# Two-layer transformer: gated linear attention, latent attention, MLPs and adaptive normalization

A Trainium2 kernel in raw Bass, and a series of changes to it. Each change is traced through the code, then its result is given.

The kernel runs a gated linear attention layer and a latent attention layer, each followed by an MLP, on activations kept as eight tiles of 128 partitions by 1024 tokens. Most operands are split into a rounded high part and a low remainder, and PE adds three products per tile in PSUM: ACT makes most of the high parts, Pool or DVE the low ones. Weights arrive in units through two alternating slots; `w_loaded`, `hi_ready`, `lo_ready` and `unit_done` pass each slot from DMA to ACT, Pool and PE. The linear attention loops over 4 heads with a 16-chunk scan, and the latent attention runs 16 heads in which each head's steps also prepare the next. There is no automatic scheduling: every order between engines comes from a semaphore count, with loop waits written as a multiple of the trip index plus a constant.

## The inputs

The reference program's inputs, by name, type and shape:

~~~text
x: float32 [1, 1024, 1024]
c: float32 [1, 1024]
positions: int32 [1, 1024]
ada_w: float32 [2, 1024, 6144]
ada_b: float32 [2, 6144]
norm_pre_g: float32 [2, 2, 1024]
norm_post_g: float32 [2, 2, 1024]
gla_w_in: float32 [1, 1024, 3088]
gla_w_gate_up: float32 [1, 16, 512]
gla_b_gate: float32 [1, 512]
gla_head_g: float32 [1, 256]
gla_w_out: float32 [1, 1024, 1024]
mla_w_in: float32 [1, 1024, 672]
mla_q_norm_g: float32 [1, 384]
mla_w_uq: float32 [1, 384, 1536]
mla_kv_norm_g: float32 [1, 256]
mla_w_ukv: float32 [1, 256, 2048]
mla_w_out: float32 [1, 1024, 1024]
gdn_w_in: float32 [0, 1024, 6176]
gdn_conv_w: float32 [0, 4, 4096]
gdn_a_log: float32 [0, 16]
gdn_dt_bias: float32 [0, 16]
gdn_norm_g: float32 [0, 128]
gdn_w_out: float32 [0, 2048, 1024]
mlp_w_up: float32 [2, 1024, 4096]
mlp_w_down: float32 [2, 4096, 1024]
~~~

## The kernel

This version passes the check below. Parts that the changes do not touch are left out, as marked.

~~~python
from contextlib import ExitStack
import concourse.bass as bass
from concourse import mybir
F32 = mybir.dt.float32
F32R = mybir.dt.float32r
I32 = mybir.dt.int32
ACT = mybir.ActivationFunctionType
ALU = mybir.AluOpType
AX = mybir.AxisListType.X
ds = bass.ds
P = 128
D = 1024
S = 1024
DEPTH = 2
HALF = 512
KT = D // P
CHUNK = 64
EPS = 1e-6
GLA_HEADS, GLA_DK, GLA_DV, GLA_RANK, GLA_TEMP = 4, 128, 256, 16, 16.0
NCH = S // CHUNK
MLA_HEADS, NOPE, ROPE, MLA_V, Q_RANK, KV_RANK = 16, 64, 32, 64, 384, 256
QT, KVT = Q_RANK // P, KV_RANK // P
THETA = 10000.0
D_FF = 4 * D
FB = 256
NFB = D_FF // FB
GLA_PER_HEAD = 6
U_GLR = 0
U_GLA = 1
U_GLA_OUT = U_GLA + GLA_PER_HEAD * GLA_HEADS
U_MLP0 = U_GLA_OUT + KT
MLP_UNITS = 2 * D * D_FF // (P * 1024)
U_MLA_IN = U_MLP0 + MLP_UNITS
MLA_IN_UNITS = QT + KVT + 1
U_MLA = U_MLA_IN + MLA_IN_UNITS
U_MLA_OUT = U_MLA + MLA_HEADS
U_MLP1 = U_MLA_OUT + KT
UNITS = U_MLP1 + MLP_UNITS
N_ADA = DEPTH * 6 * KT
C_PRE = N_ADA
C_POST = C_PRE + 2 * DEPTH * KT
C_BGATE = C_POST + 2 * DEPTH * KT
C_HEADG = C_BGATE + GLA_HEADS
C_QG = C_HEADG + GLA_DV // P
C_KVG = C_QG + QT
C_FREQ = C_KVG + KVT
C_SIGN = C_FREQ + 1
NCOL = C_SIGN + 1
ADA_FIRST = 2 * KT
PI = 3.1415925
TWO_PI = (6.28125, 1.9350051879882812e-03, 3.019916050561733e-07)
ROUND = 1.5 * 2.0 ** 23
class Steps:
    def __init__(self, eng, sem):
        self.eng, self.sem, self.base, self.k, self.per, self.i = eng, sem, 0, 0, 0, None
    def mark(self, ins):
        self.k += 1
        ins.then_inc(self.sem, 1)
        return self.at()
    def at(self):
        return self.base + self.k + (self.i * self.per if self.i is not None else 0)
    def link(self, ins):
        self.eng.wait_ge(self.sem, self.mark(ins))
    def enter(self, i, per):
        self.base, self.k, self.i, self.per = self.base + self.k, 0, i, per
    def leave(self, trips):
        assert self.k == self.per, f"{self.k} steps in a loop said to have {self.per}"
        self.base, self.k, self.i = self.base + self.per * trips, 0, None
def build(nc, x_in, units, ada, cols, cond_in, gate_up, pos_in, x_mid, sums_dram, out):
    ctx = ExitStack()
    AC = V = None
    with ctx:
        def sem(name):
            return ctx.enter_context(nc.semaphore(name))
        base = (nc.sbuf_base + 31) // 32 * 32
        KB = 1024
        def at(name, off, shape, dt=F32):
            return nc.alloc_sbuf_tensor_at(name, shape, dt, offset=base + off)
        X, WR, A, H, Y, T, M = 0, 32 * KB, 56 * KB, 120 * KB, 152 * KB, 184 * KB, 192 * KB
        C = 204 * KB
# ... lines 81 to 156 left out
        psum = ctx.enter_context(nc.psum_tensor("psum", [P, 8, HALF], F32))
        def ps(bank, c0=0, c1=HALF, r0=0, r1=P):
            return psum[r0:r1, bank, c0:c1]
        def pair(b, r0=0, r1=P):
            return psum[r0:r1, b:b + 2, :].rearrange("p a b -> p (a b)")
        def f(rounded):
            return rounded.bitcast(F32)
        def hs(half):
            return slice(half * HALF, (half + 1) * HALF)
        def blk(k):
            return slice(k * P, (k + 1) * P)
        def wait(eng, s, n):
            if not isinstance(n, int) or n > 0:
                eng.wait_ge(s, n)
# ... lines 171 to 186 left out
            def __init__(self, name):
                self.squared = sem(f"{name}_squared")
                self.summed = sem(f"{name}_summed")
                self.rstd = sem(f"{name}_rstd")
        class Pre:
            def __init__(self, name):
                self.value = sem(f"{name}_value")
                self.hi = sem(f"{name}_hi")
                self.lo = sem(f"{name}_lo")
        NX = [Norm(f"norm_x{n}") for n in range(4)]
        NY = [Norm(f"norm_y{n}") for n in range(4)]
        PRE = [Pre(f"pre{n}") for n in range(4)]
# ... lines 199 to 201 left out
        ITEMS = [(half, k) for half in range(2) for k in range(KT)]
        def sub(n):
            b = n * 3 * KT
            return b, b + KT, b + 2 * KT
        def act_w(act, j, u):
            if not isinstance(u, int) or u < UNITS:
                wait(act, unit_done, u - 1)
                act.wait_ge(w_loaded[j], (u - j) * 8 + 16)
                act.activation(w_hi[j][:], w_raw[j][:], ACT.Copy).then_inc(hi_ready, 1)
        def pool_w(pool, j, u):
            if not isinstance(u, int) or u < UNITS:
                pool.wait_ge(hi_ready, u + 1)
                pool.tensor_tensor(w_lo[j][:], w_raw[j][:], f(w_hi[j][:]), ALU.subtract).then_inc(lo_ready, 1)
        def pool_units(pool, u, n):
            with pool.Fori(0, n // 2) as i:
                for d in range(2):
                    pool_w(pool, (u + d) % 2, i * 2 + (u + d + 2))
        def dve_ada(dve, V, j, a, buf):
            V.link(dve.scalar_tensor_tensor(out=buf, in0=buf, scalar=1.0, in1=cond[:], op0=ALU.mult,
                                            op1=ALU.mult, accum_out=acc[:, j:j + 1]))
            dve.tensor_tensor(mod[:, ds(a, 1)], acc[:, j:j + 1], col[:, ds(a, 1)], ALU.add).then_inc(ada_done, 1)
        def dve_ada_ring(dve, V, j, a):
            dve.wait_ge(ada_loaded[j], (a - ADA_FIRST - j) * 8 + 16)
            dve_ada(dve, V, j, a, ada_raw[j][:])
        def act_ada_load(act, j, a):
            if not isinstance(a, int) or a < N_ADA:
                if not isinstance(a, int) or a >= ADA_FIRST + 2:
                    act.wait_ge(ada_done, a - 1)
                act.dma_start(ada_raw[j][:], ada[ds(a, 1)].rearrange("a p n -> p (a n)")).then_inc(ada_loaded[j], 16)
        def act_squares(act, nm, src, items, ring):
            for n, (half, k) in enumerate(items):
                wait(act, nm.summed, n - len(ring) + 1)
                act.activation(ring[n % len(ring)][:], src[:, k, hs(half)], ACT.Square).then_inc(nm.squared, 1)
        def act_rstd(act, nm, half, bank, dst, width, seen):
            act.wait_ge(nm.summed, seen)
            AC.link(act.activation(dst[:, hs(half)], ps(bank), ACT.Ln, bias=eps[:], scale=1.0 / width))
            act.activation(dst[:, hs(half)], dst[:, hs(half)], ACT.Exp, scale=-0.5).then_inc(nm.rstd, 1)
        def pe_sums(pe, nm, items, ring, bank, first, last):
            for n, (half, k) in enumerate(items):
                pe.wait_ge(nm.squared, n + 1)
                pe.matmul(ps(bank + half), ones[:], ring[n % len(ring)][:], start=(k == first),
                          stop=(k == last)).then_inc(nm.summed, 1)
        def pe_bridge(pe, n, post, pre):
            if post:
                pe.wait_ge(*Y_DONE[n])
                pe_sums(pe, NY[n], ITEMS, sq, 4, 0, KT - 1)
            if pre:
                pe_sums(pe, NX[pre - 1], ITEMS, sq, 6, 0, KT - 1)
        def act_bridge(act, n, post, pre):
# ... lines 251 to 255 left out
            if pre:
                m = pre - 1
                for idx, (half, k) in enumerate(ITEMS):
                    if post:
                        act.wait_ge(x_new[n], idx + 1)
                    wait(act, NX[m].summed, idx - 3)
                    act.activation(sq[idx % 4][:], x[:, k, hs(half)], ACT.Square).then_inc(NX[m].squared, 1)
                for half in range(2):
# ... lines 264 to 267 left out
        def dve_bridge(dve, n, post, pre):
            if post:
# ... lines 270 to 272 left out
                for idx, (half, k) in enumerate(ITEMS):
                    if k == 0:
                        dve.wait_ge(NY[n].rstd, half + 1)
                    V.link(dve.scalar_tensor_tensor(out=nt[idx % 2][:], in0=y[:, k, hs(half)],
                                                    scalar=mod[:, gate + k:gate + k + 1],
# ... lines 278 to 280 left out
            if pre:
                m = pre - 1
                shift, scale, _ = sub(m)
                for idx, (half, k) in enumerate(ITEMS):
                    if k == 0:
                        dve.wait_ge(NX[m].rstd, half + 1)
                    wait(dve, PRE[m].lo, idx - 3)
                    V.link(dve.scalar_tensor_tensor(out=nv[idx % 4][:], in0=x[:, k, hs(half)],
                                                    scalar=mod[:, scale + k:scale + k + 1],
# ... lines 290 to 292 left out
        def pool_pre(pool, m):
            for idx, (half, k) in enumerate(ITEMS):
                pool.wait_ge(PRE[m].hi, idx + 1)
                pool.tensor_tensor(a_lo[:, k, hs(half)], nv[idx % 4][:], f(a_hi[:, k, hs(half)]),
                                   ALU.subtract).then_inc(PRE[m].lo, 1)
# ... lines 298 to 306 left out
        def pe_unit(pe, j, u, bank, between=None):
            pe.wait_ge(lo_ready, u + 1)
            n = 0
            for k in range(KT):
                for p, (w, a) in enumerate(((w_hi, a_hi), (w_hi, a_lo), (w_lo, a_hi))):
                    for half in range(2):
                        last = pe.matmul(ps(bank + half), w[j][:, blk(k)], a[:, k, hs(half)],
                                         start=(k == 0 and p == 0), stop=(k == KT - 1 and p == 2))
                        n += 1
                        if between and n % 3 == 0:
                            between(n // 3 - 1)
            last.then_inc(unit_done, 1)
        out_free = [sem(f"out_bank_free{n}") for n in range(2)]
        def pe_out(pe, n, u0):
            pe.sem_inc(out_free[n], 2)
            with pe.Fori(0, KT // 2) as i:
                for d in range(2):
                    pe.wait_ge(out_free[n], i * 2 + (d + 1))
                    pe_unit(pe, (u0 + d) % 2, i * 2 + (u0 + d), 2 * d)
        def act_out(act, n, u0, adas):
            with act.Fori(0, KT // 2) as i:
                for d in range(2):
                    j, u = (u0 + d) % 2, i * 2 + (u0 + d)
                    act_w(act, j, u + 2)
                    if adas:
                        act_ada_load(act, (ADA_OUT + d + 1) % 2, i * 2 + (ADA_OUT + d + 1))
                    act.wait_ge(unit_done, u + 1)
                    act.wait_ge(consts, 5)
                    act.activation(y[:, ds(i * 2 + d, 1), :].rearrange("p a n -> p (a n)"), pair(2 * d),
                                   ACT.Copy).then_inc(out_free[n], 1)
        ADA_OUT = ADA_FIRST + GLA_PER_HEAD * GLA_HEADS
        def dve_out_adas(dve):
            with dve.Fori(0, KT // 2) as i:
                V.enter(i, 2)
                for d in range(2):
                    dve_ada_ring(dve, V, (ADA_OUT + d) % 2, i * 2 + (ADA_OUT + d))
                V.leave(KT // 2)
# ... lines 344 to 360 left out
        def plus(i, step, c):
            return c if i is None else i * step + c
        def pe_mlp(pe, m, u0):
            def run(kind, b, par, n, i):
                for d in range(2):
                    j, u = (u0 + n + d) % 2, plus(i, 8, u0 + n + d)
                    if kind == "up":
                        wait(pe, up_value[m], plus(i, 4, 2 * b + d - 1))
                        pe_unit(pe, j, u, 2 * d)
                        continue
                    pe.wait_ge(lo_ready, u + 1)
                    pe.wait_ge(up_lo[m], plus(i, 4, 2 * b + 2))
                    for q in range(4):
                        bank = 4 + 2 * (q % 2)
                        wait(pe, down_free[m], plus(i, 16, 8 * b + 4 * d + q + 1))
                        for k in range(2):
                            for p, (w, a) in enumerate(((w_hi, hid_hi), (w_hi, hid_lo), (w_lo, hid_hi))):
# ... lines 378 to 386 left out
        def act_mlp(act, m, u0, adas):
            def run(kind, b, par, n, i):
                for d in range(2):
# ... lines 390 to 395 left out
                    if kind == "up":
                        act.wait_ge(unit_done, u + 1)
                        wait(act, up_lo[m], plus(i, 4, 2 * b + d - 1))
                        act.activation(relu[d][:], pair(2 * d), ACT.Relu).then_inc(relu_ready[m], 1)
                        act.wait_ge(up_value[m], plus(i, 4, 2 * b + d + 1))
# ... lines 401 to 431 left out
        ADA_AT = {("up", 0, 0): (A1, 2), ("up", 1, 1): (A1 + 2, 2), ("down", 0, 0): (A1 + 4, 2),
                  ("up", 2, 0): (A1 + 6, 2), ("up", NFB - 1, 1): (A1 + 44, 2), ("down", NFB - 2, 0): (A1 + 46, 2)}
        gw_ready, gate_sum, gate_ln, gate_cum, decay_ready, kend = (sem(f"gla_{s}") for s in (
            "gate_weights", "gate_sum", "gate_ln", "gate_cum", "decay", "k_end"))
        a_ev, q_hi_s, q_lo_s = sem("gla_evacuated"), sem("gla_q_hi"), sem("gla_q_lo")
        tok_sum, tok_hi_s, tok_lo_s = sem("gla_transposed"), sem("gla_tok_hi"), sem("gla_tok_lo")
        kv_sum, st_new, st_hi_s, st_lo_s, o_sum, o_ev = (sem(f"gla_{s}") for s in (
            "kv_sum", "state", "state_hi", "state_lo", "o_sum", "o_evacuated"))
        o_normed, o_hi_s, o_lo_s = sem("gla_o_normed"), sem("gla_o_hi"), sem("gla_o_lo")
        NG = Norm("gla_head")
        QSCALE = GLA_DK ** -0.5
        def pe_gla(pe):
            pe_unit(pe, U_GLR % 2, U_GLR, 4)
            with pe.Fori(0, GLA_HEADS) as i:
                def u(d):
                    return (U_GLA + d) % 2, i * GLA_PER_HEAD + (U_GLA + d)
                pe.wait_ge(gw_ready, i + 1)
                pe.wait_ge(a_ev, i * 4 + 1)
                pe.wait_ge(NG.rstd, i * 2)
                for half in range(2):
                    last = pe.matmul(ps(4 + half), gate_w[:], glr[:, hs(half)], start=True, stop=True)
                last.then_inc(gate_sum, 1)
                pe.wait_ge(a_ev, i * 4)
                pe_unit(pe, *u(0), 0)
                pe.wait_ge(a_ev, i * 4 + 1)
                pe_unit(pe, *u(1), 2)
                pe.wait_ge(kend, i + 1)
                pe_unit(pe, *u(2), 0)
                pe.wait_ge(a_ev, i * 4 + 2)
                pe_unit(pe, *u(3), 2)
                pe.wait_ge(a_ev, i * 4 + 3)
                pe.wait_ge(o_ev, i * 4)
                for t in range(8):
                    if t >= 2:
                        pe.wait_ge(tok_lo_s, i * 8 + (t - 1))
                    for c, src in enumerate((g_k[:, blk(t)], g_v[:, 0, blk(t)], g_v[:, 1, blk(t)])):
                        last = pe.transpose(ps(6 + t % 2, c * P, c * P + P), src, ident[:])
                    last.then_inc(tok_sum, 1)
                pe_unit(pe, *u(4), 0)
                def kv(n):
                    t, r = n // 2, slice(64 * (n % 2), 64 * (n % 2) + 64)
                    if n >= 2:
                        pe.wait_ge(st_new, i * NCH + (n - 1))
                    for p, (k_, v_) in enumerate(((tok_hi, tok_hi), (tok_hi, tok_lo), (tok_lo, tok_hi))):
                        last = pe.matmul(ps(4 + n % 2, 0, GLA_DV), k_[r, t, 0:P], v_[r, t, P:384],
                                         start=(p == 0), stop=(p == 2))
                    last.then_inc(kv_sum, 1)
                def read(m):
                    pe.wait_ge(st_lo_s, i * NCH + (m + 1))
                    if m % 4 == 0 and m >= 8:
                        pe.wait_ge(o_ev, i * 4 + (m // 4 - 1))
                    cs = slice(m * CHUNK, (m + 1) * CHUNK)
                    for dt in range(2):
                        c0 = dt * 256 + (m % 4) * CHUNK
                        for p, (s_, q_) in enumerate(((st_hi, g_hi), (st_hi, g_lo), (st_lo, g_hi))):
                            last = pe.matmul(ps(6 + (m // 4) % 2, c0, c0 + CHUNK), s_[m % 2][:, blk(dt)],
                                             q_[:, cs], start=(p == 0), stop=(p == 2))
                    last.then_inc(o_sum, 1)
                def scan(n):
                    kv(n)
                    if n:
                        read(n - 1)
                pe.wait_ge(q_lo_s, i + 1)
                pe.wait_ge(tok_lo_s, i * 8 + 8)
                pe_unit(pe, *u(5), 2, between=scan)
                read(NCH - 1)
                for half in range(2):
                    pe.wait_ge(NG.squared, i * 4 + (half * 2 + 2))
                    for dt in range(2):
                        last = pe.matmul(ps(4 + half), ones[:], g_v[:, dt, hs(half)], start=(dt == 0), stop=(dt == 1))
                    last.then_inc(NG.summed, 1)
            pe.wait_ge(o_lo_s, KT)
        def act_gla(act):
            act_w(act, U_GLR % 2, U_GLR + 2)
            act.wait_ge(unit_done, U_GLR + 1)
            act.activation(glr[:], pair(4, 0, GLA_RANK), ACT.Copy).then_inc(a_ev, 1)
            with act.Fori(0, GLA_HEADS) as i:
                AC.enter(i, 2 + 2)
                def unit(d):
                    act_w(act, (U_GLA + d) % 2, i * GLA_PER_HEAD + (U_GLA + d + 2))
                    act_ada_load(act, (ADA_FIRST + d + 1) % 2, i * GLA_PER_HEAD + (ADA_FIRST + d + 1))
                    act.wait_ge(unit_done, i * GLA_PER_HEAD + (U_GLA + d + 1))
                act.wait_ge(gate_sum, i + 1)
                AC.link(act.activation(g_t1[:], pair(4), ACT.Abs, bias=gla_b[:]))
                AC.link(act.activation(g_t1[:], g_t1[:], ACT.Exp, scale=-1.0))
                act.activation(g_t1[:], g_t1[:], ACT.Ln, bias=ones[:, 0:1]).then_inc(gate_ln, 1)
                act.wait_ge(gate_cum, i + 1)
                act.activation(g_t2[:], g_t2[:], ACT.Exp, scale=1.0 / GLA_TEMP).then_inc(decay_ready, 1)
                act.activation(dec[:], g_t1[:].rearrange("p (n l) -> p n l", l=CHUNK)[:, :, CHUNK - 1],
                               ACT.Exp, scale=1.0 / GLA_TEMP).then_inc(decay_ready, 1)
                unit(0)
                for dt in range(2):
                    unit(1 + dt)
                    act.activation(g_v[:, dt, :], pair(2 - 2 * dt), ACT.Copy).then_inc(a_ev, 1)
                unit(3)
                act.activation(g_hi[:], pair(2), ACT.Copy, scale=QSCALE).then_inc(q_hi_s, 1)
# ... lines 528 to 530 left out
                unit(4)
                act.activation(g_r[:, 0, :], pair(0), ACT.Silu).then_inc(a_ev, 1)
                def leave(g):
                    act.wait_ge(o_sum, i * NCH + (4 * g + 4))
                    act.activation(g_v[:, :, 256 * g:256 * g + 256], ps(6 + g % 2).rearrange("p (a l) -> p a l", a=2),
                                   ACT.Square).then_inc(NG.squared, 1)
                    act.activation(o_all[:, ds(i * 2, 2), 256 * g:256 * g + 256],
                                   ps(6 + g % 2).rearrange("p (a l) -> p a l", a=2), ACT.Copy).then_inc(o_ev, 1)
                for n in range(NCH):
                    act.wait_ge(st_new, i * NCH + (n + 1))
# ... lines 541 to 546 left out
                unit(5)
                act.activation(g_r[:, 1, :], pair(2), ACT.Silu).then_inc(a_ev, 1)
                for half in range(2):
                    act.wait_ge(NG.summed, i * 2 + (half + 1))
                    AC.link(act.activation(g_t2[:, hs(half)], ps(4 + half), ACT.Ln, bias=eps[:], scale=1.0 / GLA_DV))
                    act.activation(g_t2[:, hs(half)], g_t2[:, hs(half)], ACT.Exp, scale=-0.5).then_inc(NG.rstd, 1)
                AC.leave(GLA_HEADS)
            for k in range(KT):
# ... lines 555 to 558 left out
        def dve_gla(dve):
            with dve.Fori(0, GLA_HEADS) as i:
                V.enter(i, 1 + 1 + NCH + 1 + 4 + GLA_PER_HEAD)
                def ada_col(d):
                    dve_ada_ring(dve, V, (ADA_FIRST + d) % 2, i * GLA_PER_HEAD + (ADA_FIRST + d))
# ... lines 564 to 601 left out
                                             op1=ALU.add).then_inc(st_new, 1)
                state(0)
                for n in range(NCH):
                    dve.wait_ge(st_hi_s, i * NCH + (n + 1))
                    if n >= 2:
                        dve.wait_ge(o_sum, i * NCH + (n - 1))
                    dve.tensor_tensor(st_lo[n % 2][:], st[n % 2][:], f(st_hi[n % 2][:]), ALU.subtract).then_inc(st_lo_s, 1)
                    if n + 1 < NCH:
                        state(n + 1)
                ada_col(5)
                dve.wait_ge(a_ev, i * 4 + 5)
                for half in range(2):
                    dve.wait_ge(NG.rstd, i * 2 + (half + 1))
                    for dt in range(2):
                        o = o_all[:, ds(i * 2 + dt, 1), hs(half)].rearrange("p a n -> p (a n)")
                        V.link(dve.scalar_tensor_tensor(out=o, in0=o, scalar=col[:, C_HEADG + dt:C_HEADG + dt + 1],
                                                        in1=g_t2[:, hs(half)], op0=ALU.mult, op1=ALU.mult))
                        dve.tensor_tensor(o, o, g_r[:, dt, hs(half)], ALU.mult).then_inc(o_normed, 1)
                V.leave(GLA_HEADS)
            for k in range(KT):
                dve.wait_ge(o_hi_s, k + 1)
                dve.tensor_tensor(a_lo[:, k, :], o_all[:, k, :], f(a_hi[:, k, :]), ALU.subtract).then_inc(o_lo_s, 1)
        NQ, NKV = Norm("mla_q"), Norm("mla_kv")
        ang_s, sin_s, tables = sem("rope_angles"), sem("rope_sines"), sem("rope_tables")
        pos_loaded, ident_s = sem("positions_loaded"), sem("identity_rounded")
        c_ev, kr_s, c_val, c_hi_s, c_lo_s = (sem(f"mla_{s}") for s in ("c_evacuated", "k_rope", "c_value", "c_hi", "c_lo"))
        fixed_s, pad_s = sem("mla_shared_rows"), sem("mla_pads")
        sc_sum, p_exp, p_hi_s, p_lo_s, pv_done = (sem(f"mla_{s}") for s in (
            "scores", "p_exp", "p_hi", "p_lo", "pv_done"))
        prep, qf_s, rp_s, qhi_s, qlo_s, khi_s, klo_s, vf_s = (sem(f"mla_{s}") for s in (
            "projected", "q_copied", "q_roped", "q_hi", "q_lo", "k_hi", "k_lo", "v_copied"))
        vt_sum, vhi_s, vlo_s, mx_sum, mx_used, mx_s, row_sum, row_s = (sem(f"mla_{s}") for s in (
            "v_transposed", "v_hi", "v_lo", "max_scores", "max_read", "max", "max_rows", "max_row_set"))
        sums_back = sem("mla_sums_back")
        o_out, sums_kept = sem("mla_o_evacuated"), [sem(f"mla_sums_kept{j}") for j in range(2)]
        sel_s, rec_s, bc_sum, on_s, oh_s, ol_s = (sem(f"mla_{s}") for s in (
            "selector", "reciprocals", "reciprocals_spread", "o_normed", "o_hi", "o_lo"))
        SM = (NOPE + ROPE) ** -0.5
        R0, R1, R2 = NOPE, NOPE + ROPE, NOPE + 2 * ROPE
        DT = NOPE + ROPE
        QI = [(half, k) for half in range(2) for k in range(QT)]
        KI = [(half, k) for half in range(2) for k in range(QT, QT + KVT)]
        BLOCKS = [(half, j, max(P * j, HALF * half), HALF * (half + 1)) for half in range(2) for j in range(4 * half + 4)]
        NB = len(BLOCKS)
        def pe_mla_in(pe):
            for m in range(MLA_IN_UNITS):
                u = U_MLA_IN + m
                wait(pe, c_ev, m - 1)
                pe_unit(pe, u % 2, u, 2 * (m % 2))
            pe_sums(pe, NQ, QI, c_sq, 4, 0, QT - 1)
            pe_sums(pe, NKV, KI, c_sq, 6, QT, QT + KVT - 1)
        def act_mla_in(act):
            act.wait_ge(PRE[2].lo, 2 * KT)
            act.dma_start(x_mid, x[:]).then_inc(x_spilled, 16)
            act.dma_start(pos_i[R0:R1], pos_in).then_inc(pos_loaded, 16)
            act.wait_ge(ada_done, N_ADA)
            act.activation(ident_r[:], ident[:], ACT.Copy).then_inc(ident_s, 1)
            act.wait_ge(ang_s, 1)
            act.activation(sin_t[R0:R1], ang[R0:R1], ACT.Sin).then_inc(sin_s, 1)
            AC.link(act.activation(turns[R0:R1], ang[R0:R1], ACT.Abs))
            act.activation(cos_t[R0:R1], turns[R0:R1], ACT.Sin, bias=halfpi[R0:R1], scale=-1.0).then_inc(sin_s, 1)
            act.wait_ge(x_spilled, 16)
            for m in range(MLA_IN_UNITS):
                u = U_MLA_IN + m
                act_w(act, u % 2, u + 2)
                act.wait_ge(unit_done, u + 1)
                if m < MLA_IN_UNITS - 1:
                    act.activation(c_f[:, m, :], pair(2 * (m % 2)), ACT.Copy).then_inc(c_ev, 1)
            act.wait_ge(c_ev, MLA_IN_UNITS - 1)
            act_squares(act, NQ, c_f, QI, c_sq)
            act.wait_ge(NQ.summed, len(QI))
            act_squares(act, NKV, c_f, KI, c_sq)
            for half in range(2):
                act_rstd(act, NQ, half, 4 + half, rstd_q, Q_RANK, QT * (half + 1))
            for half in range(2):
                act_rstd(act, NKV, half, 6 + half, rstd_kv, KV_RANK, KVT * (half + 1))
            for m in range(QT + KVT):
                act.wait_ge(c_val, m + 1)
                act.activation(c_hi[:, m, :], c_f[:, m, :], ACT.Copy).then_inc(c_hi_s, 1)
            act.wait_ge(kr_s, 1)
            for j in range(2):
                act.activation(k_hi[j][R0:R1], krope[R0:R1], ACT.Copy).then_inc(fixed_s, 1)
        def dve_mla_in(dve):
            dve.wait_ge(pos_loaded, 16)
            F, G = slice(R0, R1), col[R0:R1, C_FREQ:C_FREQ + 1]
# ... lines 687 to 705 left out
            for m in range(QT + KVT):
                r = (rstd_q if m < QT else rstd_kv)
                dve.wait_ge(NQ.rstd if m < QT else NKV.rstd, 2)
                dve.scalar_tensor_tensor(out=c_f[:, m, :], in0=c_f[:, m, :], scalar=col[:, C_QG + m:C_QG + m + 1],
                                         in1=r[:], op0=ALU.mult, op1=ALU.mult).then_inc(c_val, 1)
# ... lines 711 to 716 left out
        def pool_pads(pool):
            pool.wait_ge(unit_done, U_MLA_IN + MLA_IN_UNITS)
            pool.wait_ge(lo_ready, U_MLA + 2)
            n = 0
            for j in range(2):
                c = MLA_V * (1 - j)
                for t, v in ((k_hi[j][DT:DT + 1], -1.0), (k_lo[j][DT:DT + 1], 0.0), (q_lo[j][DT:DT + 1], 0.0),
                             (v_lo[j][:, :, c:c + 64], 0.0), (v_hi[j][:, :, c + 1:c + 64], 0.0),
                             (v_hi[j][:, :, c:c + 1], 1.0)):
                    wait(pool, pad_s, n)
                    pool.memset(f(t), v).then_inc(pad_s, 1)
                    n += 1
            pool.wait_ge(pad_s, n)
        def pe_prep(pe, s, h, j, i):
            def c(k, d=0):
                return plus(i, 2 * k, k * h + d)
            if s < 4:
                kind, half = s // 2, s % 2
                if s == 0:
                    pe.wait_ge(lo_ready, plus(i, 2, U_MLA + h + 1))
                if kind == 0:
                    wait(pe, mx_used, c(8))
                else:
                    wait(pe, row_s, c(1))
                tiles = range(QT) if kind == 0 else range(QT, QT + KVT)
                for t in tiles:
                    for p, (w, a) in enumerate(((w_hi, c_hi), (w_hi, c_lo), (w_lo, c_hi))):
                        last = pe.matmul(ps(4 + s), w[(U_MLA + j) % 2][:, blk(t)], a[:, t, hs(half)],
                                         start=(t == tiles[0] and p == 0), stop=(t == tiles[-1] and p == 2))
                last.then_inc(prep if s < 3 else unit_done, 1)
            elif s == 5:
                for t in range(8):
                    last = pe.transpose(ps(4, 64 * t, 64 * t + 64), v_f[64:128, blk(t)], ident[64:128, 64:128])
                last.then_inc(vt_sum, 1)
            elif 6 <= s < 10:
                if s == 6:
                    pe.wait_ge(qhi_s, c(2, 2))
                    pe.wait_ge(klo_s, c(2, 2))
                    pe.wait_ge(fixed_s, 2)
                for t in (2 * (s - 6), 2 * (s - 6) + 1):
                    if t == 1:
                        pe.wait_ge(vlo_s, c(1, 1))
                    if t >= 2:
                        pe.wait_ge(mx_used, c(8, t - 1))
                    b = 6 - 2 * (t % 2)
                    for k0 in range(0, P * (t + 1), HALF):
                        k1 = min(k0 + HALF, P * (t + 1))
                        last = pe.matmul(ps(b + k0 // HALF, 0, k1 - k0), q_hi[j][0:R1, blk(t)], k_hi[j][0:R1, k0:k1],
                                         start=True, stop=True)
                    last.then_inc(mx_sum, 1)
            elif s == 12:
                pe.wait_ge(mx_s, c(1, 1))
                for t in range(8):
                    last = pe.matmul(ps(6 + t // 4, P * (t % 4), P * (t % 4) + P),
                                     mx_r[:, t:t + 1].to_broadcast([P, P]), ident_r[:], start=True, stop=True)
                last.then_inc(row_sum, 1)
        def projected(eng, s, h, i):
            if s < 3:
                eng.wait_ge(prep, plus(i, 6, 3 * h + s + 1))
            else:
                eng.wait_ge(unit_done, plus(i, 2, U_MLA + h + 1))
        def act_prep(act, s, h, j, i):
            def c(k, d=0):
                return plus(i, 2 * k, k * h + d)
            if s < 4:
                kind, half = s // 2, s % 2
                projected(act, s, h, i)
                if kind == 0:
                    wait(act, qlo_s, c(2, half - 1))
                    act.activation(q_f[0:R0, hs(half)], ps(4 + s, r1=R0), ACT.Copy).then_inc(qf_s, 1)
                else:
                    act.activation(k_hi[j][0:R0, hs(half)], ps(4 + s, r1=R0), ACT.Copy).then_inc(khi_s, 1)
                    act.activation(v_f[R0:P, hs(half)], ps(4 + s, r0=R0), ACT.Copy).then_inc(vf_s, 1)
            elif s == 4:
                for half in range(2):
                    act.wait_ge(rp_s, c(2, half + 1))
                    act.wait_ge(qf_s, c(2, half + 1))
                    act.activation(q_hi[j][0:R1, hs(half)], q_f[0:R1, hs(half)], ACT.Copy).then_inc(qhi_s, 1)
                act_w(act, (U_MLA + j) % 2, plus(i, 2, U_MLA + h + 2))
            elif s == 5:
                act.wait_ge(vt_sum, c(1, 1))
                act.activation(v_hi[j][:, :, 64 * j:64 * j + 64], ps(4).rearrange("p (t c) -> p t c", c=64),
                               ACT.Copy).then_inc(vhi_s, 1)
            elif s == 12:
                act.wait_ge(row_sum, c(1, 1))
                act.activation(q_hi[j][DT:DT + 1], pair(6, DT, DT + 1), ACT.Copy).then_inc(row_s, 1)
        def dve_prep(dve, s, h, j, i):
            def c(k, d=0):
                return plus(i, 2 * k, k * h + d)
            if s < 2:
                projected(dve, s, h, i)
                V.link(dve.tensor_tensor(q_f[R0:R1, hs(s)], ps(4 + s, r0=R0, r1=R1), cos_t[R0:R1, hs(s)], ALU.mult))
                V.link(dve.tensor_tensor(rope_t[R0:R1], ps(4 + s, r0=R1, r1=R2), sin_t[R0:R1, hs(s)], ALU.mult))
                dve.tensor_tensor(q_f[R0:R1, hs(s)], q_f[R0:R1, hs(s)], rope_t[R0:R1], ALU.add).then_inc(rp_s, 1)
                dve.wait_ge(rp_s, c(2, s + 1))
            elif s < 4:
                half = s % 2
                dve.wait_ge(khi_s, c(2, half + 1))
                dve.tensor_tensor(k_lo[j][0:R0, hs(half)], ps(4 + s, r1=R0), f(k_hi[j][0:R0, hs(half)]),
                                  ALU.subtract).then_inc(klo_s, 1)
            elif s == 4:
                for half in range(2):
                    dve.wait_ge(qhi_s, c(2, half + 1))
                    dve.tensor_tensor(q_lo[j][0:R1, hs(half)], q_f[0:R1, hs(half)], f(q_hi[j][0:R1, hs(half)]),
                                      ALU.subtract).then_inc(qlo_s, 1)
            elif s == 5:
                dve.wait_ge(vhi_s, c(1, 1))
                vs = slice(64 * j, 64 * j + 64)
                dve.tensor_tensor(v_lo[j][:, :, vs], ps(4).rearrange("p (t c) -> p t c", c=64), f(v_hi[j][:, :, vs]),
                                  ALU.subtract).then_inc(vlo_s, 1)
            elif 6 <= s < 10:
                for t in (2 * (s - 6), 2 * (s - 6) + 1):
                    dve.wait_ge(mx_sum, c(8, t + 1))
# ... lines 830 to 833 left out
                if s == 9:
                    dve.wait_ge(mx_used, c(8, 8))
                    dve.wait_ge(dve_s, V.at())
                    V.link(dve.tensor_tensor(mx[64:128], mx[64:128], mx2[64:128], ALU.max))
                    wait(dve, row_s, c(1))
                    dve.tensor_copy(mx_r[:], mx[:]).then_inc(mx_s, 1)
        PREP_V = 2 * 2 + 8 + 1
        def pe_v_ready(pe, h, i):
            for s_ in (vf_s, qf_s, rp_s):
                pe.wait_ge(s_, plus(i, 4, 2 * h + 2))
        def pe_head(pe, h, j, i, follow):
            def c(k, d=0):
                return plus(i, 2 * k, k * h + d)
# ... lines 847 to 872 left out
                                         start=(t == 0 and p == 0), stop=(t == 4 * half + 3 and p == 2))
                    last.then_inc(pv_done, 1)
        def act_head(act, h, j, i, follow):
            def c(k, d=0):
                return plus(i, 2 * k, k * h + d)
            rows = slice(64 * j, 64 * j + 64)
            srow = 64 * (1 - j)
            def leave(half):
                act.wait_ge(pv_done, c(NB, (4 if half == 0 else NB) + 4))
                act.wait_ge(consts, 5)
                act.activation(o_un[rows, ds(plus(i, 1, h // 2), 1), hs(half)].rearrange("p a n -> p (a n)"),
                               ps(half, r0=64 * j, r1=64 * j + 64), ACT.Copy)
                wait(act, sums_kept[j], plus(i, 16, 8 * (h - j)))
                act.activation(sums[srow:srow + 1, hs(half)], ps(half, r0=srow, r1=srow + 1), ACT.Copy).then_inc(o_out, 1)
            for s in range(NB + 3):
                if s < NB:
                    half, t, q0, q1 = BLOCKS[s]
                    act.wait_ge(sc_sum, c(NB, s + 1))
                    act.wait_ge(p_lo_s, c(NB, s + 1))
                    act.activation(p_f[s % 4][:, 0:q1 - q0], ps(2 + s % 2, 0, q1 - q0), ACT.Exp,
                                   scale=SM).then_inc(p_exp, 1)
                if follow:
                    act_prep(act, s, h + 1, 1 - j, i)
                if s == 7:
                    leave(0)
            leave(1)
            act.wait_ge(o_out, c(2, 4))
            act.dma_start(sums_dram[ds(plus(i, 2, h), 1), :], sums[srow:srow + 1, :]).then_inc(sums_kept[j], 16)
        def dve_head(dve, h, j, i, follow):
            for s in range(NB + 3):
# ... lines 903 to 919 left out
        def mla_heads(eng, head, prep_step, steps=None):
            for s in range(NB + 1):
                if s == 5 and prep_step is pe_prep:
                    pe_v_ready(eng, 0, None)
                prep_step(eng, s, 0, 0, None)
            with eng.Fori(0, MLA_HEADS // 2 - 1) as i:
                if steps:
                    steps.enter(i, 2 * (8 + PREP_V))
                head(eng, 0, 0, i, True)
                head(eng, 1, 1, i, True)
                if steps:
                    steps.leave(MLA_HEADS // 2 - 1)
            head(eng, MLA_HEADS - 2, 0, None, True)
            head(eng, MLA_HEADS - 1, 1, None, False)
        def pool_prep(pool, s, h, j, i):
            if s == 4:
                pool_w(pool, (U_MLA + j) % 2, U_MLA + h + 2)
        def all_kept(eng):
            eng.wait_ge(sums_back, 16)
        def pe_mla_norm(pe):
            pe.wait_ge(sel_s, 3)
            pe.wait_ge(o_out, 2 * MLA_HEADS + 2)
            for m in range(KT):
                if m >= 4:
# ... lines 944 to 949 left out
        def dve_mla_norm(dve):
            all_kept(dve)
            for half in range(2):
                dve.reciprocal(recip[:, hs(half)], sums_all[:, hs(half)]).then_inc(rec_s, 1)
            for m in range(KT):
                dve.wait_ge(bc_sum, m + 1)
                dve.tensor_tensor(o_un[:, m, :], o_un[:, m, :], pair(2 * (m % 4)), ALU.mult).then_inc(on_s, 1)
                if m:
                    low(dve, m - 1)
            low(dve, KT - 1)
        def low(dve, m):
            dve.wait_ge(oh_s, m + 1)
            dve.tensor_tensor(a_lo[:, m, :], o_un[:, m, :], f(a_hi[:, m, :]), ALU.subtract).then_inc(ol_s, 1)
        def act_mla_norm(act):
            for j in range(2):
                act.wait_ge(sums_kept[j], 16 * MLA_HEADS // 2)
            act.dma_start(sums_all[:], sums_dram).then_inc(sums_back, 16)
            for m in range(KT):
                act.wait_ge(on_s, m + 1)
                act.activation(a_hi[:, m, :], o_un[:, m, :], ACT.Copy).then_inc(oh_s, 1)
            act.wait_ge(ol_s, KT)
            act.dma_start(x[:], x_mid).then_inc(x_loaded[2], 16)
        def pool_select(pool):
            all_kept(pool)
            pool.memset(select[:], 1.0).then_inc(sel_s, 1)
            pool.wait_ge(sel_s, 1)
            pool.affine_select(out=select[:], in_=select[:], compare_op=ALU.is_ge, fill=0.0, base=0,
                               pattern=[[1, S]], channel_multiplier=-MLA_V).then_inc(sel_s, 1)
# ... lines 978 to 980 left out
        Y_DONE = [(out_free[0], KT + 2), (down_free[0], 8 * NFB + 2), (out_free[1], KT + 2), (down_free[1], 8 * NFB + 2)]
        with nc.Block() as block:
            @block.sync
            def _(sp):
                def load(j, u):
                    sp.dma_start(w_raw[j][:], units[ds(u, 1)].rearrange("a p n -> p (a n)")).then_inc(w_loaded[j], 16)
# ... lines 987 to 1003 left out
            def _(pool):
# ... lines 1005 to 1016 left out
                def zero_y(n):
                    pool.wait_ge(x_new[n], 2 * KT)
                    pool.memset(y[:], 0.0).then_inc(y_zeroed, 1)
# ... lines 1020 to 1024 left out
                pool_pads(pool)
                pool.sem_inc(p_lo_s, 4)
                mla_heads(pool, pool_head, pool_prep)
                pool_select(pool)
# ... lines 1029 to 1033 left out
            def _(act):
                nonlocal AC
                AC = Steps(act, act_s)
# ... lines 1037 to 1041 left out
                for u in range(2):
                    act_w(act, u, u)
                act.wait_ge(consts, 5)
                act.wait_ge(x_loaded[0], 16)
                act_bridge(act, None, False, 1)
                act_gla(act)
                act_out(act, 0, U_GLA_OUT, True)
                act_bridge(act, 0, True, 2)
                act_mlp(act, 0, U_MLP0, True)
                act_bridge(act, 1, True, 3)
                act_mla_in(act)
                act.sem_inc(p_exp, 2)
                act.sem_inc(o_out, 2)
                mla_heads(act, act_head, act_prep)
                act_mla_norm(act)
                act_out(act, 1, U_MLA_OUT, False)
                act_bridge(act, 2, True, 4)
                act_mlp(act, 1, U_MLP1, False)
                act_bridge(act, 3, True, 0)
            @block.vector
            def _(dve):
                nonlocal V
                V = Steps(dve, dve_s)
                def fold(count, *which):
                    for n, what in which:
                        dve_fold(dve, n, what)
                    dve.wait_ge(folded, count)
# ... lines 1069 to 1115 left out
def kernel(**inputs):
# ... lines 1117 to 1120 left out
    def tiles(w):
        k, m = w.shape
        return w.reshape(k // P, P, m // P, P).transpose(2, 1, 0, 3).reshape(m // P, P, k)
    def padded(w, n):
        return np.concatenate([w, np.zeros((w.shape[0], n - w.shape[1]), w.dtype)], axis=1)
# ... lines 1126 to 1152 left out
    def columns(v):
        return v.reshape(-1, P).T
# ... lines 1155 to 1157 left out
    place[NOPE:NOPE + ROPE, 0] = np.tile(freq, 2)
# ... lines 1159 to 1172 left out
    args = [nc.dram_tensor(n, a.shape, mybir.dt.from_np(a.dtype), kind="ExternalInput").ap() for n, a in arrays.items()]
    x_mid = nc.dram_tensor("x_mid", (P, KT, S), F32, kind="Internal").ap()
    sums = nc.dram_tensor("sums", (MLA_HEADS, S), F32, kind="Internal").ap()
    out = nc.dram_tensor("out", (P, KT, S), F32, kind="ExternalOutput").ap()
# ... lines 1177 to 1180 left out
~~~

## The check

Each version is built for the chip and then run in the instruction-level simulator with its race detector on. The run must end, and the outputs must be finite and agree with the reference within bounds. A version can fail by a data race (a PSUM bank conflict among them), a semaphore race, a deadlock, NaN or inf, wrong values, a read of memory that it has not written, or a refusal by the build. The simulator fills memory that was never written with NaN and refuses most reads of bytes that still belong to an earlier tile.

## Change 1, to the kernel above

~~~diff
--- before.py
+++ after.py
@@ -451,9 +451,7 @@
                 for half in range(2):
                     last = pe.matmul(ps(4 + half), gate_w[:], glr[:, hs(half)], start=True, stop=True)
                 last.then_inc(gate_sum, 1)
-                pe.wait_ge(a_ev, i * 4)
                 pe_unit(pe, *u(0), 0)
-                pe.wait_ge(a_ev, i * 4 + 1)
                 pe_unit(pe, *u(1), 2)
                 pe.wait_ge(kend, i + 1)
                 pe_unit(pe, *u(2), 0)
~~~

The change removes two of PE's `a_ev` waits in `pe_gla`, the ones in front of `pe_unit` for `u(0)` and for `u(1)`. Two things are to be checked: whether every read of banks 2 and 3 for the previous head is over before `u(1)` writes them, and whether every read of banks 0 and 1 for the previous head is over before `u(0)` writes them.

The last unit that a head writes to banks 2 and 3 is `pe_unit(pe, *u(5), 2, between=scan)`. ACT reads it with `act.activation(g_r[:, 1, :], pair(2), ACT.Silu).then_inc(a_ev, 1)`. `a_ev` gets 1 from the `glr` copy and 4 in each head: two `g_v` copies, `g_r[:, 0, :]` and `g_r[:, 1, :]`. The previous head's last Silu therefore brings it to `i * 4 + 1`. PE still waits for that number in `pe.wait_ge(a_ev, i * 4 + 1)` in front of the gate matmuls, and `u(1)` comes later in the same program. The removed wait asked for the same value a second time.

Banks 0 and 1 are last written by `u(4)`, and the Silu into `g_r[:, 0, :]` reads them. That is the third of the four increments. The earlier content, from `u(2)`, left through the `g_v` copy of `pair(0)`, the second one. Both lie below `i * 4 + 1`. The removed wait asked for `i * 4`, one less than the gate wait has already obtained, so `u(0)` also starts on banks whose reads are over.

Verdict: it passes the check.

Result: the version passed the check.

## Change 2, on top of change 1

~~~diff
--- before.py
+++ after.py
@@ -447,7 +447,7 @@
                     return (U_GLA + d) % 2, i * GLA_PER_HEAD + (U_GLA + d)
                 pe.wait_ge(gw_ready, i + 1)
                 pe.wait_ge(a_ev, i * 4 + 1)
-                pe.wait_ge(NG.rstd, i * 2)
+                pe.wait_ge(NG.rstd, i * 2 + 2)
                 for half in range(2):
                     last = pe.matmul(ps(4 + half), gate_w[:], glr[:, hs(half)], start=True, stop=True)
                 last.then_inc(gate_sum, 1)
@@ -458,7 +458,7 @@
                 pe.wait_ge(a_ev, i * 4 + 2)
                 pe_unit(pe, *u(3), 2)
                 pe.wait_ge(a_ev, i * 4 + 3)
-                pe.wait_ge(o_ev, i * 4)
+                pe.wait_ge(o_ev, i * 4 + 4)
                 for t in range(8):
                     if t >= 2:
                         pe.wait_ge(tok_lo_s, i * 8 + (t - 1))
@@ -477,7 +477,7 @@
                 def read(m):
                     pe.wait_ge(st_lo_s, i * NCH + (m + 1))
                     if m % 4 == 0 and m >= 8:
-                        pe.wait_ge(o_ev, i * 4 + (m // 4 - 1))
+                        pe.wait_ge(o_ev, i * 4 + (m // 4 + 3))
                     cs = slice(m * CHUNK, (m + 1) * CHUNK)
                     for dt in range(2):
                         c0 = dt * 256 + (m % 4) * CHUNK
@@ -503,6 +503,8 @@
             act_w(act, U_GLR % 2, U_GLR + 2)
             act.wait_ge(unit_done, U_GLR + 1)
             act.activation(glr[:], pair(4, 0, GLA_RANK), ACT.Copy).then_inc(a_ev, 1)
+            act.sem_inc(NG.rstd, 2)
+            act.sem_inc(o_ev, 4)
             with act.Fori(0, GLA_HEADS) as i:
                 AC.enter(i, 2 + 2)
                 def unit(d):
@@ -609,7 +611,7 @@
                 ada_col(5)
                 dve.wait_ge(a_ev, i * 4 + 5)
                 for half in range(2):
-                    dve.wait_ge(NG.rstd, i * 2 + (half + 1))
+                    dve.wait_ge(NG.rstd, i * 2 + (half + 3))
                     for dt in range(2):
                         o = o_all[:, ds(i * 2 + dt, 1), hs(half)].rearrange("p a n -> p (a n)")
                         V.link(dve.scalar_tensor_tensor(out=o, in0=o, scalar=col[:, C_HEADG + dt:C_HEADG + dt + 1],
@@ -880,7 +882,7 @@
                 act.wait_ge(consts, 5)
                 act.activation(o_un[rows, ds(plus(i, 1, h // 2), 1), hs(half)].rearrange("p a n -> p (a n)"),
                                ps(half, r0=64 * j, r1=64 * j + 64), ACT.Copy)
-                wait(act, sums_kept[j], plus(i, 16, 8 * (h - j)))
+                act.wait_ge(sums_kept[j], plus(i, 16, 8 * (h - j) + 16))
                 act.activation(sums[srow:srow + 1, hs(half)], ps(half, r0=srow, r1=srow + 1), ACT.Copy).then_inc(o_out, 1)
             for s in range(NB + 3):
                 if s < NB:
@@ -960,7 +962,7 @@
             dve.tensor_tensor(a_lo[:, m, :], o_un[:, m, :], f(a_hi[:, m, :]), ALU.subtract).then_inc(ol_s, 1)
         def act_mla_norm(act):
             for j in range(2):
-                act.wait_ge(sums_kept[j], 16 * MLA_HEADS // 2)
+                act.wait_ge(sums_kept[j], 16 * MLA_HEADS // 2 + 16)
             act.dma_start(sums_all[:], sums_dram).then_inc(sums_back, 16)
             for m in range(KT):
                 act.wait_ge(on_s, m + 1)
@@ -1050,6 +1052,8 @@
                 act_mla_in(act)
                 act.sem_inc(p_exp, 2)
                 act.sem_inc(o_out, 2)
+                for j in range(2):
+                    act.sem_inc(sums_kept[j], 16)
                 mla_heads(act, act_head, act_prep)
                 act_mla_norm(act)
                 act_out(act, 1, U_MLA_OUT, False)
~~~

The change has ACT add 2 to `NG.rstd`, 4 to `o_ev` and 16 to each `sums_kept[j]` up front, and raises the printed waits on them. Two things are to be checked: whether every wait on these semaphores still stands for the same completed work, and whether `sums_kept[j]` counts finished stores correctly when `sem_inc` and DMAs both raise it.

`act.sem_inc(NG.rstd, 2)` and `act.sem_inc(o_ev, 4)` stand before ACT's head loop, behind a wait for unit `U_GLR`, which PE issues before its own loop. PE's `NG.rstd` wait goes from `i * 2` to `i * 2 + 2` and DVE's from `half + 1` to `half + 3`. The `o_ev` waits go from `i * 4` to `i * 4 + 4` and from `m // 4 - 1` to `m // 4 + 3`. Each threshold rises by the amount added, so each still needs the same number of `Exp` or `leave` increments. In head 0 PE asks for 2 and 4, which the additions supply without any later PE work.

`sums_kept[j]` starts at 16, and each store adds 16. Trip i asks for `16 * i + 16`, the offset plus i stores; heads 14 and 15 ask for 8 * 14 + 16 = 128, the offset plus seven. `act_mla_norm` asks for 144, the offset plus eight. The Trainium skill's page "DMA: Bandwidth & Descriptors" says that only a transfer's full 16 means its data landed. `leave` runs before the next store of that j, so one store per semaphore is in flight and no partial count can fill a threshold.

Verdict: it passes the check.

Result: the version passed the check.

## Change 3, to the kernel above

This one passes the check and is taken as given; a later change starts from it.

~~~diff
--- before.py
+++ after.py
@@ -752,10 +752,9 @@
                 if s == 6:
                     pe.wait_ge(qhi_s, c(2, 2))
                     pe.wait_ge(klo_s, c(2, 2))
+                    pe.wait_ge(vlo_s, c(1, 1))
                     pe.wait_ge(fixed_s, 2)
                 for t in (2 * (s - 6), 2 * (s - 6) + 1):
-                    if t == 1:
-                        pe.wait_ge(vlo_s, c(1, 1))
                     if t >= 2:
                         pe.wait_ge(mx_used, c(8, t - 1))
                     b = 6 - 2 * (t % 2)
@@ -792,11 +791,10 @@
                     act.wait_ge(rp_s, c(2, half + 1))
                     act.wait_ge(qf_s, c(2, half + 1))
                     act.activation(q_hi[j][0:R1, hs(half)], q_f[0:R1, hs(half)], ACT.Copy).then_inc(qhi_s, 1)
-                act_w(act, (U_MLA + j) % 2, plus(i, 2, U_MLA + h + 2))
-            elif s == 5:
                 act.wait_ge(vt_sum, c(1, 1))
                 act.activation(v_hi[j][:, :, 64 * j:64 * j + 64], ps(4).rearrange("p (t c) -> p t c", c=64),
                                ACT.Copy).then_inc(vhi_s, 1)
+                act_w(act, (U_MLA + j) % 2, plus(i, 2, U_MLA + h + 2))
             elif s == 12:
                 act.wait_ge(row_sum, c(1, 1))
                 act.activation(q_hi[j][DT:DT + 1], pair(6, DT, DT + 1), ACT.Copy).then_inc(row_s, 1)
~~~

## Change 4, on top of change 3

~~~diff
--- before.py
+++ after.py
@@ -744,7 +744,10 @@
                         last = pe.matmul(ps(4 + s), w[(U_MLA + j) % 2][:, blk(t)], a[:, t, hs(half)],
                                          start=(t == tiles[0] and p == 0), stop=(t == tiles[-1] and p == 2))
                 last.then_inc(prep if s < 3 else unit_done, 1)
-            elif s == 5:
+            elif s == 4:
+                pe.wait_ge(vf_s, c(2, 2))
+                pe.wait_ge(qf_s, c(2, 2))
+                pe.wait_ge(rp_s, c(2, 2))
                 for t in range(8):
                     last = pe.transpose(ps(4, 64 * t, 64 * t + 64), v_f[64:128, blk(t)], ident[64:128, 64:128])
                 last.then_inc(vt_sum, 1)
@@ -791,10 +794,11 @@
                     act.wait_ge(rp_s, c(2, half + 1))
                     act.wait_ge(qf_s, c(2, half + 1))
                     act.activation(q_hi[j][0:R1, hs(half)], q_f[0:R1, hs(half)], ACT.Copy).then_inc(qhi_s, 1)
+                act_w(act, (U_MLA + j) % 2, plus(i, 2, U_MLA + h + 2))
+            elif s == 5:
                 act.wait_ge(vt_sum, c(1, 1))
                 act.activation(v_hi[j][:, :, 64 * j:64 * j + 64], ps(4).rearrange("p (t c) -> p t c", c=64),
                                ACT.Copy).then_inc(vhi_s, 1)
-                act_w(act, (U_MLA + j) % 2, plus(i, 2, U_MLA + h + 2))
             elif s == 12:
                 act.wait_ge(row_sum, c(1, 1))
                 act.activation(q_hi[j][DT:DT + 1], pair(6, DT, DT + 1), ACT.Copy).then_inc(row_s, 1)
~~~

The change moves PE's transposes of `v_f` from step 5 to step 4, behind waits on `vf_s`, `qf_s` and `rp_s`, and returns ACT's `v_hi` copy to step 5. Two things are to be checked: whether those counts cover every write of `v_f` and read of bank 4, and whether ACT and DVE can reach them without later PE work.

`v_f[R0:P, hs(half)]` is written by ACT in steps 2 and 3, each time raising `vf_s`, so `c(2, 2)` = 2h + 2 covers both halves. Bank 4 is filled by PE's step 0, after the `mx_used` wait for the previous head's score tiles. ACT reads rows 0 to 63 and raises `qf_s`. DVE reads the other rows in two `V.link` instructions, each waited for before the add that raises `rp_s`. The counts 2h + 2 include these increments, so bank 4 is read out when the transposes write it.

ACT's steps 0 to 3 wait for `projected`, which is PE's steps 0 to 3, and for `qlo_s` of the preceding head. In `act_head` step 3 first takes block 3's `Exp`, whose scores belong to step 3; its `p_lo_s` threshold, with Pool's 4 added, concerns only earlier heads. DVE's steps 0 and 1 wait for `projected` and for DVE's own counts. Nothing there needs PE's step 4. The `vt_sum` wait stands in ACT's step 5, behind all of it, and `vhi_s` and `vlo_s` follow before PE's step 6.

Verdict: it passes the check.

Result: the version passed the check.

## Change 5, to the kernel above

~~~diff
--- before.py
+++ after.py
@@ -505,6 +505,8 @@
             act_w(act, U_GLR % 2, U_GLR + 2)
             act.wait_ge(unit_done, U_GLR + 1)
             act.activation(glr[:], pair(4, 0, GLA_RANK), ACT.Copy).then_inc(a_ev, 1)
+            act.sem_inc(NG.rstd, 2)
+            act.sem_inc(o_ev, 4)
             with act.Fori(0, GLA_HEADS) as i:
                 AC.enter(i, 2 + 2)
                 def unit(d):
~~~

The change has ACT add 2 to `NG.rstd` and 4 to `o_ev` before the head loop of `act_gla`, leaving the waits on them as they are. Two things are to be checked: whether DVE's `NG.rstd` wait holds it until that half of `g_t2` is written, and whether PE's `o_ev` wait in `read` holds it until `leave` has emptied the bank.

In head 0 DVE's closing loop follows waits for `a_ev` at `i * 4 + 5` = 5 and, for half 0, for `NG.rstd` at `i * 2 + (half + 1)` = 1. The fifth `a_ev` is the Silu into `g_r[:, 1, :]`, which ACT issues before its loop of `Ln` and `Exp` over `g_t2`. `act.sem_inc(NG.rstd, 2)` ran before the head loop, so `NG.rstd` holds 2 with no `Exp` of that loop done, and DVE goes on. Its `scalar_tensor_tensor` reads columns 0 to 511 of `g_t2` for dt = 0. After that Silu ACT waits only for `NG.summed`, which PE raises after ACT's squares, and then `ACT.Ln` writes the same columns. No line orders this write against DVE's read: a data race on `g_t2`, with DVE multiplying by values that are not the norm.

In `read` the `o_ev` wait asks for 1 at m = 8 and 2 at m = 12 in head 0. The 4 added beforehand meet both, so that wait no longer stands for an emptied bank. `read` keeps its `st_lo_s` wait; the `g_t2` pair has no second line, and it decides.

Verdict: it fails with a data race.

Result: the version failed with a data race.

~~~text
RaceCondition: Single-core race (core 0)
WRITE(g_t2_102) without proper synchronization with prior op READ(g_t2_102) which is DVE instruction #142, but this WRITE is only synchronized with DVE instructions through #139.
Prior Instruction I-2906 : DVE TensorScalarPtr out=[dt.float32@o_all_93_set:R[DVE_tmp_2904][[8192, 128], [1, 512]]] in=[dt.float32@o_all_93_set:R[DVE_tmp_2904][[8192, 128], [1, 512]], dt.float32@col_65_set+164:[[173, 128], [1, 1]], dt.float32@g_t2_102_set:[[1024, 128], [1, 512]]] op0=AluOpType.mult reverse0=False op1=AluOpType.mult reverse1=False apply_transpose=False is_tensor_scalar_addr=False is_scalar_tensor_tensor=True is_tensor_tensor_scan=False negate_second_output=False  update:S[dve_steps]++1
[cut]
~~~

## Change 6, on top of change 2

~~~diff
--- before.py
+++ after.py
@@ -451,14 +451,16 @@
                 for half in range(2):
                     last = pe.matmul(ps(4 + half), gate_w[:], glr[:, hs(half)], start=True, stop=True)
                 last.then_inc(gate_sum, 1)
+                pe.wait_ge(a_ev, i * 4)
                 pe_unit(pe, *u(0), 0)
+                pe.wait_ge(a_ev, i * 4 + 1)
                 pe_unit(pe, *u(1), 2)
                 pe.wait_ge(kend, i + 1)
                 pe_unit(pe, *u(2), 0)
                 pe.wait_ge(a_ev, i * 4 + 2)
                 pe_unit(pe, *u(3), 2)
                 pe.wait_ge(a_ev, i * 4 + 3)
-                pe.wait_ge(o_ev, i * 4 + 4)
+                pe.wait_ge(o_ev, i * 4)
                 for t in range(8):
                     if t >= 2:
                         pe.wait_ge(tok_lo_s, i * 8 + (t - 1))
~~~

The change restores the `a_ev` waits before `u(0)` and `u(1)` and lowers the `o_ev` wait before PE's transposes from `i * 4 + 4` to `i * 4`. Two things are to be checked: whether the previous head's `leave` reads of banks 6 and 7 are over before the transposes write them, and whether both `a_ev` counts are reached without later PE work.

`leave` reads bank `6 + g % 2` with a Square that raises `NG.squared`, then with a Copy that raises `o_ev`. With 4 added beforehand, `pe.wait_ge(o_ev, i * 4)` asks for `i * 4 - 4` copies, which omits the previous head's four. At that head's end, though, PE waits for its fourth square before the second `NG.summed` increment, and ACT waits for that increment before its last `Ln` and `Exp`. All four Squares, each with its Copy directly behind, therefore precede that `Exp` in ACT's program, and the Trainium skill's page "PSUM — Partial Sum Buffer" gives ScalarE a strict FIFO queue. The `Exp` raises `NG.rstd`. PE's `pe.wait_ge(NG.rstd, i * 2 + 2)`, 2 added plus two per earlier head, holds PE at the head's top, so the transposes find banks 6 and 7 read out.

The restored `a_ev` waits ask for `i * 4` and `i * 4 + 1`. PE has already waited for `i * 4 + 1` in front of the gate matmuls. That number is the `glr` copy plus four per earlier head, the last being the Silu of `u(5)`, a unit PE issued in the previous head. Both waits are met on arrival.

Verdict: it passes the check.

Result: the version passed the check.
